# A change to a kernel

A Trainium2 kernel in raw Bass. Each change is traced through the code before it is run; then its result is given, and at the end why.

## The inputs

From the reference program:

~~~python
D_MODEL = 1024
BATCH = 1
SEQ = 512
DEPTH = 1
MIX_WIDTH = D_MODEL
POOL_WIDTH = D_MODEL // 4
POOL_WINDOWS = (2, 4, 8, 16)
POOL_GROUP = POOL_WIDTH // len(POOL_WINDOWS)
HEAD_DIM = 64
ATTN_WIDTH = MIX_WIDTH - POOL_WIDTH
N_HEADS = ATTN_WIDTH // HEAD_DIM
DILATED_CONFIGS = ((128, 1), (512, 4), (2048, 16))
BLOCK = 128
ROPE_THETA = 10000.0
IN_WIDTH = POOL_WIDTH + 3 * ATTN_WIDTH
_FF_RAW = -(-8 * D_MODEL // 3)
D_FF = ((_FF_RAW + 255) // 256) * 256
EPS = 1e-6
CHUNK = 64
Q_BLOCK = 128
H_DIFF = 4
H_FOX = 6
H_CHUNK = 6
N_PREV_CHUNKS = 8
REL_CLIP = 128
D_FF_2 = 2816
CONV_WIDTH = 3
PLE_DIM = 256
NEG_INF = -1e30
W_DIFF = H_DIFF * HEAD_DIM
W_FOX = H_FOX * HEAD_DIM
W_CHUNK = H_CHUNK * HEAD_DIM
MIX_WIDTH_2 = W_DIFF + W_FOX + W_CHUNK
IN_SIZES = (W_DIFF,) * 5 + (W_FOX,) * 3 + (H_FOX,) + (W_CHUNK,) * 3
IN_COLS = sum(IN_SIZES)
IN_SPLITS = tuple(int(c) for c in np.cumsum(IN_SIZES)[:-1])
_drawn_inputs = setup_inputs
def setup_inputs(seed=0):
    out = dict(first_inputs(seed))
    for name, value in second_inputs(seed + 1).items():
        if name != "x":
            out[name + "_2"] = value
    return out
def setup_inputs(seed=0):
    import zlib
    import numpy as np
    out = dict(_drawn_inputs(seed))
    spreads = {}
    factors = {'qk_gain_2': 3.888,
     'lam_params_2': 8.0,
     'subln_gain_2': 5.3,
     'rel_bias_2': 8.0,
     'conv_b_2': 6.306,
     'ln_ple_2': 38.568,
     'ln_ffn_2': 3.699}
    for name, (base, spread) in spreads.items():
        noise = np.random.default_rng([zlib.crc32(name.encode()), seed]).standard_normal(out[name].shape)
        drawn = base * np.exp(spread * noise) if base else spread * noise
        out[name] = __import__('jax').numpy.asarray(drawn.astype(out[name].dtype))
    for name, factor in factors.items():
        out[name] = (out[name] * factor).astype(out[name].dtype)
    return out
~~~

## The kernel

This version passes the check below. Parts that the changes do not touch are left out, as marked.

~~~python
from contextlib import ExitStack
import numpy as np
import concourse.bass as bass
from concourse import mybir
P = 128
S = 512
T = S // P
D = 1024
KB = D // P
FF = 2816
MT = FF // P
HD = 64
# ... lines 13 to 15 left out
RB = 2
CHUNK = KB * CW
QUARTER = CHUNK // 4
KIB = 1024
HALF = 256
# ... lines 21 to 46 left out
STRASSEN = 9
STEPS = 2 * STRASSEN
# ... lines 49 to 59 stand in the diff
    if i < STRASSEN:
        return ("P1", "P5", "P6", "P4")
    return ("P3", "P2", "P7") if i == STEPS - 1 else ("P2", "P3", "P7")
def steps_before(d, i):
    return 7 * STRASSEN * d + 4 * min(i, STRASSEN) + 3 * max(i - STRASSEN, 0)
def part_at(d, i, name):
    return steps_before(d, i) + order_of(d, i).index(name) + 1
def step_end(d, i):
# ... lines 68 to 75 stand in the diff
    shared = d and (i > 0 or k > 2)
    return 5 * STRASSEN * d + 3 * min(i, STRASSEN) + 2 * max(i - STRASSEN, 0) + k - shared
# ... lines 78 to 84 stand in the diff
    return SEVEN * p + (k + 4)
def gate_pieces_done(q, k):
# ... lines 87 to 92 left out
    first = [("post", 0), ("pre", 0), ("post", 1), ("pre", 1), ("hook", 0)]
# ... lines 94 to 113 left out
    return sum(w for _, w in columns(chunk))
# ... lines 115 to 143 left out
    elif kind in ("S", "exp", "N", "T", "E", "PV"):
        k = [i for i, c in enumerate(chunks) if c[0] in ATTENDED and s[1] in maps_of(c)][0]
    elif kind in ("N2", "mix", "T2"):
        k = [i for i, c in enumerate(chunks) if c == ("d", s[1])][0]
    elif kind in ("split", "split_lo", "split_rest"):
# ... lines 149 to 168 left out
        self.at, self.early = {}, early
# ... lines 170 to 180 left out
def mixer_plan(chunks, units, diff_maps, tables, outs, late):
    b = int(diff_maps > 0)
    slots, first = Slots({k for k, chunk in enumerate(chunks) if chunk[0] == "d"}), {}
# ... lines 184 to 190 left out
        first[k] = n
# ... lines 192 to 209 left out
    end = n
# ... lines 211 to 246 left out
    at = -1
    for n, (m, t) in enumerate(units):
        at = max(at + 1, ready[m // 2])
# ... lines 250 to 290 left out
def block1_plan():
# ... lines 292 to 294 left out
    late = [(("out", 0, 2), ("poolmix", 1)), (("out", 0, 3), None), (("out", 1, 2), None), (("out", 1, 3), None)]
    return chunks, units, mixer_plan(chunks, units, 0, {}, (0, 2, 4, 6), late)
def block2_plan():
# ... lines 298 to 305 left out
    late = [(("out", 0, 2), ("mixT", 1)), (("out", 1, 2), ("mixT", 1)), (("out", 0, 3), None), (("out", 1, 3), None)]
# ... lines 307 to 325 left out
def two_blocks_kernel(nc, A, out):
# ... lines 327 to 402 left out
        m.bank, m.returned, given = {}, {}, []
# ... lines 404 to 420 left out
    def down_slot(i):
        assert C_DOWN1 % 2 == C_DOWN2 % 2
        return (C_DOWN1 + i) % 2
# ... lines 424 to 428 left out
    def ring_free(mx, k):
        earlier = [j for j, at_ in mx.ring_at.items() if at_ == mx.ring_at[k] - 2]
# ... lines 431 to 442 left out
        first = (9, 7, 4, 0)[t]
        return slice(first, first + t + 1)
    with ExitStack() as ctx:
        def sb(name, shape, dt=F32):
            return ctx.enter_context(nc.sbuf_tensor(name, shape, dt))
# ... lines 448 to 453 stand in the diff
        w_hi = sb("w_hi", [P, 2, CHUNK], F32R)
# ... lines 455 to 479 left out
        arena_start = nc.sbuf_base - int(arena_kib * KIB)
        ps = ctx.enter_context(nc.psum_tensor("ps", [P, 8, 512], F32))
# ... lines 482 to 487 stand in the diff
        y_scaled = at("y_scaled", 60, [P, 2, D])
# ... lines 489 to 493 left out
        pT = at("pT", 92, [P, RB, S])
# ... lines 495 to 503 left out
        p1, p35, p5 = (at(name, kib, [P, 2, HALF]) for name, kib in (("p1", 88), ("p35", 90), ("p5", 92)))
        t_sums = [at(f"t_sum{i}", 20 + 4 * i, [P, KH, HALF]) for i in range(4)]
        t_hi = [at(f"t_hi{i}", kib, [P, KH, HALF], F32R) for i, kib in enumerate((60, 68, 76))]
        t_lo = [at(f"t_lo{i}", kib, [P, KH, HALF], F32R) for i, kib in enumerate((64, 72, 84))]
        t3_lo = at("t3_lo", 88, [P, KH, HALF], F32R)
        t4_hi = at("t4_hi", 98.5, [P, KH, HALF], F32R)
        t4_lo = [at(f"t4_lo{i}", kib, [P, KH // 2, HALF], F32R) for i, kib in enumerate((96, 106))]
# ... lines 511 to 517 stand in the diff
        mixT = at("mixT", 0, [P, KB, S])
        work = at("work", 16, [P, T, CW])
        vs = at("vs", 20, [P, 3, T, 2, P], F32R)
        out_hi = [[at(f"out_hi{b}{j}", kib, [P, RB, S], F32R) for j, kib in enumerate(((24, 58), (24, 20))[b])] for b in range(2)]
        out_lo = [[at(f"out_lo{b}{j}", kib, [P, RB, S], F32R) for j, kib in enumerate(((66, 62), (28, 36))[b])] for b in range(2)]
# ... lines 523 to 652 left out
        gate_rest = sem("gate_rest")
        t_sum2 = sem("t_sum2")
# ... lines 655 to 661 stand in the diff
        first_sums_lo = sem("first_sums_lo")
        rows_hi = sem("rows_hi")
        rows_lo = sem("rows_lo")
        row_sums = sem("row_sums")
        row_diffs = sem("row_diffs")
        down_part = sem("down_part")
        down_copied = sem("down_copied")
        down_summed = sem("down_summed")
        down_fixed = sem("down_fixed")
# ... lines 671 to 673 left out
        EARLY_PARTS = len(columns(mixers[1].chunks[0]))
        def by_cols(slot):
            return [w[:, slot, :].rearrange("p (k n) -> p k n", k=KB) for w in (w_raw, w_hi, w_lo)]
        def by_rows(slot):
            return [w[:, slot, :].rearrange("p (k n) -> p k n", k=RB) for w in (w_raw, w_hi, w_lo)]
# ... lines 679 to 688 left out
        TOK1, TOK2 = slice(0, HALF), slice(HALF, S)
# ... lines 690 to 767 left out
        def source_rows(src, j):
            at_ = 2 * OUT_ORDER[src[1]][j] if isinstance(src, tuple) else 2 * j
            return (src[0] if isinstance(src, tuple) else src)[:, bass.ds(at_, RB), :]
        def turned_rows(b, t):
            first = 2 * t if b else (4, 2, 4, 6)[t]
            return ps[:, first:first + 2, :].rearrange("p a (k n) -> p (a k) n", n=P)
# ... lines 774 to 790 stand in the diff
            j = i % STRASSEN
            return hid[:, RB * j:RB * j + RB, :]
        def diagonal_rows(i):
            return rows_of_step(i).rearrange("p k (h n) -> p (k h) n", n=HALF)[:, 0:4:3, :]
        def kept(n):
            first = (0, 8)[n]
            return hid[:, first:first + 7:2, TOK2].rearrange("p (a h) n -> p a h n", h=2)
        def halves(row):
            return row.rearrange("p (h n) -> p h n", n=HALF)
        def bank_of(name, a):
            return ps[:, BANKS[name][a], :]
        block = ctx.enter_context(nc.Block())
        @block.sync
        def _(sp):
            def load(c, slot, src, rows=False, first=False):
                if not first:
                    sp.wait_ge(lo_done, 4 * (c - 1))
                dst = (by_rows if rows else by_cols)(slot)[0]
                sp.dma_start(dst, src).then_inc(raw_in[slot], 16)
            def cols(w, col):
                return w.rearrange("(k p) n -> p k n", p=P)[:, :, bass.ds(col, CW)]
            def rows(w):
# ... lines 813 to 834 stand in the diff
                    load(c0 + j, (c0 + j) % 2, rows(w)[c], rows=True)
            def mixed_pairs(w, c0):
# ... lines 837 to 840 left out
                sp.wait_ge(lo_done, 4 * (c0 + 2 * WHOLE - 1))
                for half in range(2):
                    ks = slice(KH * half, KH * half + KH)
                    sp.dma_start(gate[:, ks, :], cols(w, CW * WHOLE)[:, ks, :]).then_inc(raw_gate[half], 16)
                sp.wait_ge(lo_done, 4 * (c0 + 2 * WHOLE))
                sp.dma_start(val, cols(w, CW * WHOLE + FF)).then_inc(raw_val, 16)
                with sp.Fori(1, N_MIXED) as q:
                    for half, (sem_, value) in enumerate(((gate_w_sums, 4 * q), (gate_w_lo, gate_pieces_done(q - 1, 2)))):
                        ks = slice(KH * half, KH * half + KH)
                        sp.wait_ge(sem_, value)
                        sp.dma_start(gate[:, ks, :], cols(w, CW * q + CW * WHOLE)[:, ks, :]).then_inc(raw_gate[half], 16)
                    sp.wait_ge(val_w_lo, 4 * q)
                    sp.dma_start(val, cols(w, CW * q + (CW * WHOLE + FF))).then_inc(raw_val, 16)
            def blocks(gate, up):
# ... lines 855 to 857 left out
                for e, w in enumerate((gate, up)):
                    sp.wait_ge(lo_done, 4 * (C_UP1 + e + 3))
                    sp.dma_start(by_cols((C_UP1 + e) % 2)[0], cols(w, 2 * CW)).then_inc(raw_block[e], 16)
                with sp.Fori(1, N_BLOCK // 2) as i:
                    for e, w in enumerate((gate, up)):
                        sp.wait_ge(piece_lo, round_done(2 * i + (e - 2)))
                        sp.wait_ge(w_sums, 8 * i + (4 * e - 4))
                        sp.dma_start(by_cols((C_UP1 + e) % 2)[0], cols(w, CW * i + 2 * CW)).then_inc(raw_block[e], 16)
            def load_projection(mx, n):
                c, (k, kb0, kbs) = mx.c0 + n, mx.loads[n]
                w = A["w_in_2" if mx.b else "w_in"][0].rearrange("(k p) n -> p k n", p=P)[:, kb0:kb0 + kbs, :]
                dst = projection_weights(mx, n)[0]
                if c >= 2:
                    sp.wait_ge(lo_done, 4 * (c - 1))
                at_ = 0
                for col, wide in columns(mx.chunks[k]):
                    sp.dma_start(dst[:, :, at_:at_ + wide], w[:, :, col:col + wide]).then_inc(raw_in[c % 2], 16)
                    at_ += wide
            def const(dst, src, **kw):
                sp.dma_start(dst, src, **kw).then_inc(const_in, 16)
# ... lines 878 to 921 left out
        def _(pool):
            chain = [0]
            def link(ins):
                chain[0] += 1
                ins.then_inc(pool_chain, 1)
                pool.wait_ge(pool_chain, chain[0])
# ... lines 928 to 959 left out
            def mixer(mx):
                own_n, own_d = mx.cnt.of[mx.steps[0]]["N"], 0
                for s in mx.orders["pool"]:
# ... lines 963 to 1003 left out
                    elif kind in ("widen", "mean", "pool_d"):
                        m = s[1]
                        u, d, spare = pool_u[:, m, :], pool_d[:, m, :], (pool_d[:, 1, :], pool_u[:, 0, :])[m]
                        if kind == "widen":
                            j = s[2]
                            dst, src = (spare, d)[j % 2], (u, spare, d, spare)[j]
# ... lines 1010 to 1029 left out
            def gate_sums(j, first=False):
# ... lines 1031 to 1039 left out
                pool.wait_ge(gate_w_sums, 4 * j + 2)
                pool.tensor_tensor(s4, a12, s2, ALU.subtract).then_inc(gate_w_sums, 1)
# ... lines 1042 to 1066 stand in the diff
                                          down_piece(w_hi, 0, name).bitcast(F32), ALU.subtract)
            def block_sums(j, e, first=False):
# ... lines 1069 to 1117 left out
            sources = []
            for col, wide in columns(mixers[1].chunks[0]):
                sources.append((slice(at_, at_ + wide), w[:, :, col:col + wide]))
                at_ += wide
# ... lines 1122 to 1138 stand in the diff
            for i in range(2):
                pool.dma_start(tables[:, i, :], A["rel_table"][:, i, :]).then_inc(table_in[i], 16)
# ... lines 1141 to 1143 left out
            link(pool.memset(tri[:, :], 1.0))
# ... lines 1145 to 1158 left out
            gate_sums(0, first=True)
            with pool.Fori(1, N_MIXED) as q:
                gate_sums(q)
            pool.wait_ge(gate_part, SEVEN * (N_MIXED - 1) + 1)
            down_sums_of(1, 0)
# ... lines 1164 to 1174 stand in the diff
            def split_hi(c, slot, quarter, free):
                if quarter == 0:
                    act.wait_ge(raw_in[slot], raw_count(c))
                    if free is not None:
                        act.wait_ge(products_done, free)
                q = slice(QUARTER * quarter, QUARTER * quarter + QUARTER)
                act.activation(w_hi[:, slot, q], w_raw[:, slot, q], ACT.Copy).then_inc(hi_done, 1)
            def projection_hi(mx, n, piece):
# ... lines 1183 to 1191 left out
                act.activation(w_hi[:, slot, q], w_raw[:, slot, q], ACT.Copy).then_inc(hi_done, 2 + both)
# ... lines 1193 to 1197 left out
            def norm(b, post, g_y, hooks):
                for kind, t in norm_steps(b):
# ... lines 1200 to 1212 left out
                    elif kind == "turned":
                        act.wait_ge(h_turned, n + 1)
                        for part, done in turned_parts(b, t, half_hi, h_hi_done):
                            act.activation(h_hi[:, part, P * t:P * t + P], turned_rows(b, t)[:, part, :], ACT.Copy)\
                                .then_inc(done, 1)
                    elif kind == "hook" and t < len(hooks):
                        hooks[t]()
            def values_hi(mx, k, t):
                act.wait_ge(products_done, mx.cnt.of["proj", k, 1, t]["product"] + 1)
                if value_pair(mx, k) >= 3:
                    earlier = pair_map(mx, value_pair(mx, k) - 3) + 1
                    act.wait_ge(shared_filled, mx.cnt.of["PV", earlier]["shared"] + 1)
                act.activation(values(mx, k, t)[0], value_columns(t), ACT.Copy).then_inc(v_hi_done, 1)
            def mixer(mx):
                for s in mx.orders["act"]:
# ... lines 1228 to 1239 left out
                    elif kind == "turn":
# ... lines 1241 to 1245 left out
                        for i in range(2):
                            rows = head_rows(i)[0]
                            act.activation(ring[rows, tiles[i], :], ps[rows, bank, :], ACT.Copy,
                                           scale=turn_scale(mx, g, rows)).then_inc(turn_hi_done, 1)
                    elif kind == "copy":
                        tiles, turned = turn_of(mx, s[1], 0)[1], mx.cnt.of["turn", s[1], 0]["turn"]
                        act.wait_ge(turn_hi_done, 2 * (turned + 1))
                        for i in range(2):
                            rows, others = head_rows(i)
# ... lines 1255 to 1282 left out
                    elif kind == "PV":
                        act.wait_ge(shared_filled, of["shared"] + 1)
                        act.activation(tmp[0:HD, :], ps[HD:P, mx.bank[s], :], ACT.Copy).then_inc(pv_low_done, 1)
                    elif kind == "out_rows":
# ... lines 1287 to 1291 left out
                        act.activation(out_hi[mx.b][j][:, k, :], mixT[:, RB * c + k, :], ACT.Copy).then_inc(out_hi_done, 1)
# ... lines 1293 to 1305 left out
                    elif kind == "decay":
                        act.wait_ge(ft_zeroed, 1)
                        act.wait_ge(shared_filled, of["shared"] + 1)
                        act.activation(ft[0:6, :], ps[0:6, mx.bank[s], :], ACT.Copy).then_inc(ft_hi_done, 1)
            def early_negated_hi(half):
                if half == 0:
                    act.wait_ge(early_high, 16 * EARLY_PARTS)
# ... lines 1313 to 1315 left out
            def last_rows(src, j, c0, ready, free, last_free, last_ready=()):
                for s, v in ready:
                    act.wait_ge(s, v)
                sem_, value = free
                act.wait_ge(sem_, value)
                act.activation(st_hi[:, 0, :, :], source_rows(src, j), ACT.Copy).then_inc(st_hi_done, 1)
                for t in range(T):
                    split_hi(c0, c0 % 2, t, None)
                sem_, value = last_free
                act.wait_ge(sem_, value)
                for s, v in last_ready:
                    act.wait_ge(s, v)
                act.activation(st_hi[:, 1, :, 0:P], source_rows(src, j + 1)[:, :, 0:P], ACT.Copy).then_inc(last_rows_hi, 1)
                for t in range(T):
                    split_hi(c0 + 1, (c0 + 1) % 2, t, None)
# ... lines 1331 to 1342 stand in the diff
                    act.wait_ge(hid_done, MT * d + RB * (i % STRASSEN) + RB)
                    src = diagonal_rows(i) if i < STRASSEN else rows_of_step(i)[:, 1:2, TOK1]
                elif i < STRASSEN:
                    act.wait_ge(row_sums, STRASSEN * d + i + 1)
                    src = halves(rows_of_step(i)[:, 0, :])
                else:
                    act.wait_ge(row_diffs, STRASSEN * d + i - STRASSEN + 1)
                    src = row_diff[:, i % 2, :, :]
                if i >= 2:
                    act.wait_ge(down_part, quarters_free(d, i, A_QUARTER, range(first, end)))
                act.activation(row_quarters(st_hi, i, first, end), src, ACT.Copy).then_inc(rows_hi, 1)
            def first_copied(d):
                act.wait_ge(down_part, part_at(d, STRASSEN - 1, "P1"))
                for a in range(2):
# ... lines 1357 to 1362 stand in the diff
                    for sem_, value in slot_free[0:1]:
                        act.wait_ge(sem_, value)
                    down_high(d, i, "B11")
                    rows_high(d, i, 0)
                    for sem_, value in slot_free[1:2]:
                        act.wait_ge(sem_, value)
                    down_high(d, i, "T1")
                    down_high(d, i, "T2")
                    rows_high(d, i, 1)
                    for sem_, value in slot_free[2:3]:
                        act.wait_ge(sem_, value)
                    down_high(d, i, "T4")
                for i in range(STRASSEN, STEPS):
                    down_high(d, i, "B2")
                    rows_high(d, i, 0)
                    down_high(d, i, "T3")
                    rows_high(d, i, 1)
# ... lines 1380 to 1393 left out
            def block_swiglu():
                def hi(name, e):
                    act.activation(piece(w_hi, name, e), piece_source(name, e), ACT.Copy).then_inc(piece_hi, 1)
                def turned_hi(n):
                    act.activation(turned_sum(n)[0], t_sums[n - 1][:, :, :], ACT.Copy).then_inc(t_hi_done, 1)
                def copy(dst, name, e):
                    act.activation(dst[:, e, :], acc(name, e), ACT.Copy).then_inc(part_copied, 1)
# ... lines 1401 to 1447 left out
                def period(p, e, last=False):
# ... lines 1449 to 1470 left out
                    hi("S3", 1 - e)
                    if last:
                        rows_high(0, 0, 1)
                    act.wait_ge(part_done, parts_done(p, 5))
                    if last:
                        down_high(0, 0, "T2")
                    else:
                        hi("A12", e)
                    if e == 0:
                        act.wait_ge(sum_done, sums_read(p, 2))
                        act.activation(late_gate, late_gate, ACT.Silu)
                    act.wait_ge(part_done, parts_done(p, 6))
                    copy(p35, "B", 1 - e)
                    if last:
                        down_high(0, 0, "T4")
                    else:
                        act.wait_ge(w_sums, 4 * p + 11)
                        hi("S4", e)
                    act.wait_ge(part_done, parts_done(p, 7))
                    if e == 0:
# ... lines 1491 to 1499 left out
            def conv_swiglu(c0, g0, hid0):
                def tap(dst, m, src, col, sem_):
                    act.activation(dst[:, m, :], src, ACT.Identity, bias=conv_cols[:, 3, bass.ds(col, 1)],
                                   scale=conv_cols[:, 2, bass.ds(col, 1)]).then_inc(sem_, 1)
# ... lines 1504 to 1506 left out
                def hi(name):
                    act.activation(gate_piece(w_hi, name), gate_source(name), ACT.Copy).then_inc(gate_w_hi, 1)
# ... lines 1509 to 1511 left out
                def turned_hi(n):
                    act.wait_ge(t_sum2, n)
                    act.activation(t4_hi[:, :, :] if n == 4 else turned_sum2(n)[0], t_sums[n - 1][:, :, :], ACT.Copy).then_inc(t_hi_done2, 1)
                def copy(dst, name, e):
                    act.activation(dst[:, :], gate_acc(name, e), ACT.Copy).then_inc(gate_copied, 1)
                def whole_pair(i):
                    for q in range(4 if i else 0):
                        split_hi(2 * i + (c0 + 1), (c0 + 1) % 2, q, 4 * i + g0)
                    if i == 0:
                        act.wait_ge(small_turned, 1)
                        act.activation(pT[:, :, :], ps[:, 4:6, :], ACT.Copy).then_inc(pT_done, 1)
# ... lines 1523 to 1624 left out
                q = N_MIXED - 1
                mixed_pair(q, 1, last=True)
                act.wait_ge(gate_part, SEVEN * q + 7)
                act.activation(ps[:, 1, TOK1], gate_acc("A", 1), ACT.Copy).then_inc(gate_rest, 1)
                second_tap(q, q + WHOLE)
                down_high(1, 0, "T2")
                down_high(1, 0, "T4")
                second_value(q, q + WHOLE)
                silu(q + WHOLE, 1)
            def first_square(t):
                act.wait_ge(x_in[t], 16)
                mean_square(x[:, t, :], x_ss[:, t:t + 1]).then_inc(x_squared, 1)
                squared[1] += 1
            def first_high(t, half):
                act.wait_ge(h_turned if half else half_turned, t + 1)
                act.activation(h_hi[:, features(half), P * t:P * t + P], turned_rows(0, t)[:, features(half), :], ACT.Copy)\
# ... lines 1641 to 1698 left out
        def _(dve):
            chain = [0]
            def link(ins):
                chain[0] += 1
                ins.then_inc(dve_chain, 1)
                dve.wait_ge(dve_chain, chain[0])
# ... lines 1705 to 1769 left out
            def rows_of_projection(mx, s):
# ... lines 1771 to 1794 left out
                else:
# ... lines 1796 to 1799 left out
                    ins = dve.tensor_tensor(heads_of(work[:, t, :]), heads_of(bank[:, 0:CW]),
# ... lines 1801 to 1807 left out
            def lower_parts(mx, s, of):
# ... lines 1809 to 1811 left out
                for i, tile in enumerate(tiles):
                    rows, others = head_rows(i)
                    dve.wait_ge(turn_hi_done, 2 * of["turn"] + i + 1)
                    low = ring[others, tile, :] if key else ring[rows, tile + 2, :]
                    ins = dve.scalar_tensor_tensor(out=low, in0=ps[rows, bank, :],
# ... lines 1817 to 1825 left out
            def combine(mx, pair):
                bank = ps[:, mx.bank["PVd", pair], :].rearrange("p (n d) -> p n d", d=HD)
                dve.wait_ge(od_squared, pair + 1)
                sums = den_d[:, 2 * T * pair:2 * T * pair + 2 * T]
# ... lines 1830 to 1854 left out
                dve.tensor_tensor_reduce(out=prob[:, u % NPROB, 0:kn], in0=ps[:, mx.bank["S", m, t], 0:kn], in1=table, scale=-1.0,
                                         scalar=BIG, op0=ALU.add, op1=ALU.min, accum_out=neg_max[:, u % 8:u % 8 + 1])\
# ... lines 1857 to 1943 left out
            def last_rows(src, j, c0, st0, stage, d=None):
# ... lines 1945 to 1956 left out
                if d is not None:
                    add_kept(d, "P3", 1)
# ... lines 1959 to 1961 left out
                if d is not None:
# ... lines 1963 to 1978 stand in the diff
                    src = diagonal_rows(i) if i < STRASSEN else rows_of_step(i)[:, 1:2, TOK1]
                else:
                    src = halves(rows_of_step(i)[:, 0, :]) if i < STRASSEN else row_diff[:, i % 2, :, :]
                dve.wait_ge(rows_hi, rows_at(d, i, k + 1))
                dve.tensor_tensor(row_quarters(st_lo, i, first, end), src, row_quarters(st_hi, i, first, end).bitcast(F32),
# ... lines 1984 to 2001 stand in the diff
                        for a in range(2):
                            dve.tensor_tensor(first_two[:, a, :], bank_of("P6", a), first_copy[:, a, :], ALU.add)\
# ... lines 2004 to 2010 stand in the diff
                    rows_low(d, i, 1)
# ... lines 2012 to 2018 stand in the diff
                    dve.tensor_tensor(piece(w_lo, name, e), piece_source(name, e), piece(w_hi, name, e).bitcast(F32),
# ... lines 2020 to 2024 left out
                def token_sum(n):
                    dst = by_tiles(t_sums[n - 1][:, :, :])
                    if n == 2:
                        dve.wait_ge(t_sum, 1)
                        dve.tensor_tensor(dst, unsplit(1), by_tiles(t_sums[0][:, :, :]), ALU.subtract).then_inc(t_sum, 1)
# ... lines 2030 to 2157 left out
            def conv_swiglu(c0, g0):
# ... lines 2159 to 2186 left out
                def turned_lo(n):
                    dve.wait_ge(t_hi_done2, n)
                    if n == 4:
                        for i, low in enumerate(t4_lo):
                            ks = slice(2 * i, 2 * i + 2)
                            ins = dve.tensor_tensor(low[:, :, :], t_sums[3][:, ks, :], t4_hi[:, ks, :].bitcast(F32), ALU.subtract)
# ... lines 2193 to 2196 left out
                def token_sum(n):
                    t = t_sums[n - 1][:, :, :]
                    b11, b12, b21, b22 = ([tokens_of(h, half, tok).bitcast(F32) for h in (h_hi, h_lo)]
# ... lines 2200 to 2205 left out
                    ins = dve.tensor_tensor(t, t, more[1], ALU.add)
                    if len(less) > 1:
                        link(ins)
                        ins = dve.tensor_tensor(t, t, less[1], ALU.subtract)
# ... lines 2210 to 2359 left out
        def _(pe):
# ... lines 2361 to 2389 left out
            def own_bank(mx, s):
                if mx.returned[s]:
                    sem_, value = mx.returned[s]
# ... lines 2393 to 2434 left out
            def mixer(mx):
                for s in mx.orders["pe"]:
# ... lines 2437 to 2471 left out
                    elif kind == "poolproj":
                        k, m, part = s[1:]
# ... lines 2474 to 2679 left out
            def part(bank, name, e, rows_hi, rows_lo, first, count, weights=None):
# ... lines 2681 to 2870 left out
~~~

## The check

Each version is built for the chip and then run in the instruction-level simulator with its race detector on. The run must end, and the outputs must be finite and agree with the reference within bounds. A version can fail by a data race, a semaphore race, a deadlock, NaN or inf, wrong values, a read of memory that it has not written, or a refusal by the build. The simulator fills memory that was never written with NaN and refuses most reads of bytes that still belong to an earlier tile.

## Change 1, to the kernel above

~~~diff
--- before.py
+++ after.py
@@ -49,11 +49,13 @@
 PLAIN = MT // RB - STRASSEN
 LEFT, RIGHT = slice(0, 512), slice(512, 1024)
 BANKS = {"P1": (0, 2), "P2": (0, 2), "P6": (1, 3), "P3": (1, 3), "P5": (4, 6), "P7": (4, 6), "P4": (5, 7)}
-W_QUARTER = {"P1": 0, "P5": 1, "P6": 2, "P4": 3, "P2": 0, "P3": 1, "P7": 2}
+SUMMED = 4
+W_QUARTER = {"P1": 0, "P5": 1, "P6": 3, "P4": 2, "P2": 0, "P3": 1, "P7": 2}
 A_QUARTER = {"P1": 0, "P4": 1, "P6": 2, "P5": 3, "P2": 0, "P3": 1, "P7": 2}
 W_LOW = {"P1": 1, "P5": 2, "P6": 3, "P4": 3, "P2": 1, "P3": 1, "P7": 2}
 A_LOW = {"P1": 1, "P4": 1, "P5": 2, "P6": 2, "P2": 1, "P3": 2, "P7": 2}
-W_PIECES = {"B11": (0, 1), "T1": (1, 2), "T2": (2, 3), "T4": (3, 4), "T24": (2, 4), "B2": (0, 2), "T3": (2, 3)}
+W_PIECES = {"B11": (0, 1), "T1": (1, 2), "T2": (3, 4), "T4": (2, 3), "BT": (0, 2), "T24": (2, 4), "B2": (0, 2), "T3": (2, 3)}
+SUMS_OF = {"T1": 1, "BT": 1, "T2": 2, "T4": 3, "T24": 3, "T3": 1}
 def order_of(d, i):
     if i == 0:
         return (("P5", "P4", "P6", "P1"), ("P5", "P1", "P4", "P6"))[d]
@@ -68,8 +70,18 @@
     return steps_before(d, i + 1)
 def quarters_free(d, i, table, quarters):
     return max(part_at(d, i - 2, name) for name in order_of(d, i - 2) if table[name] in quarters)
+def down_place(i):
+    return (1, 0, 2, 3, 4, 5)[(i - 1) % 6] if i else 0
+def before_in_place(i):
+    earlier = [n for n in range(i) if down_place(n) == down_place(i)]
+    return earlier[-1] if earlier else None
 def weight_sums_at(d, i, k):
-    return 4 * STRASSEN * d + 3 * min(i, STRASSEN) + max(i - STRASSEN, 0) + k
+    return 3 * SUMMED * d + 3 * i + k
+def added_at(d, i, k):
+    def sums(n):
+        return 0 if n < SUMMED else 3 if n < STRASSEN else 1
+    same = [n for n in range(STEPS) if down_place(n) == down_place(i)]
+    return 16 * (d * sum(sums(n) for n in same) + sum(sums(n) for n in same if n < i) + k)
 def weights_hi_at(d, i, k):
     return 6 * STRASSEN * d + 4 * min(i, STRASSEN) + 2 * max(i - STRASSEN, 0) + k
 def weights_lo_at(d, i, k):
@@ -78,7 +90,8 @@
 def rows_at(d, i, k):
     return 2 * STEPS * d + 2 * i + k
 def raw_at(d, i):
-    return 16 * sum(1 if n < STRASSEN else 2 for e in range(d + 1) for n in range(i % 2, i + 1 if e == d else STEPS, 2))
+    same = [n for n in range(STEPS) if down_place(n) == down_place(i)]
+    return 16 * sum(1 if n < STRASSEN else 2 for e in range(d + 1) for n in same if e < d or n <= i)
 def round_done(j, k=SEVEN):
     return SEVEN * j + (k - 2)
 def parts_done(p, k):
@@ -448,6 +461,7 @@
         def sem(name):
             return ctx.enter_context(nc.semaphore(name))
         x = sb("x", [P, T, D])
+        h_start = nc.sbuf_base
         h_hi = sb("h_hi", [P, KB, S], F32R)
         h_lo = sb("h_lo", [P, KB, S], F32R)
         w_raw = sb("w_raw", [P, 2, CHUNK])
@@ -482,6 +496,7 @@
         def at(name, kib, shape, dt=F32):
             assert kib * KIB + int(np.prod(shape[1:])) * 4 <= arena_kib * KIB, name
             return nc.alloc_sbuf_tensor_at(name, shape, dt, offset=arena_start + int(kib * KIB))
+        h_raw = nc.alloc_sbuf_tensor_at("h_raw", [P, 4, 4, 512], F32, offset=h_start)
         hid = at("hid", 0, [P, MT, S])
         st_hi = at("st_hi", 44, [P, 2, RB, S], F32R)
         st_lo = at("st_lo", 52, [P, 2, RB, S], F32R)
@@ -511,7 +526,6 @@
         first_late_hi = at("first_late_hi", 36, [P, 2, KH, P], F32R)
         first_late_lo = at("first_late_lo", 40, [P, 2, KH, P], F32R)
         gate_p1, gate_p35, gate_p5 = (at(f"gate_p{n}", kib, [P, HALF]) for n, kib in ((1, 48), (35, 49), (5, 50)))
-        t_sum_w = [at(f"t_sum_w{i}", kib, [P, 3, 512]) for i, kib in enumerate((60, 68))]
         first_two = at("first_two", 74, [P, 2, 512])
         first_copy = at("first_copy", 78, [P, 2, 512])
         row_diff = at("row_diff", 104, [P, 2, 2, HALF])
@@ -655,7 +669,8 @@
         t_hi_done2 = sem("t_hi_done2")
         t_lo_done2 = sem("t_lo_done2")
         t_sum = sem("t_sum")
-        down_raw = [sem("down_raw0"), sem("down_raw1")]
+        down_raw = [sem(f"down_raw{n}") for n in range(6)]
+        down_added = [sem(f"down_added{n}") for n in range(6)]
         down_sums = sem("down_sums")
         down_hi = sem("down_hi")
         down_lo = sem("down_lo")
@@ -774,17 +789,18 @@
         def features(half):
             return slice(KH * half, KH * half + KH)
         def down_raw_of(i):
-            return by_rows(down_slot(i))[0]
+            n = down_place(i)
+            if n < 2:
+                return w_raw[:, down_slot(n), :].rearrange("p (k n) -> p k n", n=512)
+            return h_raw[:, n - 2, :, :]
+        def weight_sum_ready(d, i, k):
+            return (down_sums, weight_sums_at(d, i, k)) if i < SUMMED else (down_added[down_place(i)], added_at(d, i, k))
         def down_piece(w, i, name):
             first, end = W_PIECES[name]
             return w[:, down_slot(i), 512 * first:512 * end]
         def down_source(i, name):
-            if name == "B11":
-                return down_raw_of(i)[:, 0, LEFT]
-            if name == "B2":
-                return down_raw_of(i)[:, 1, :]
-            first, end = {"T1": (0, 1), "T2": (1, 2), "T4": (2, 3), "T24": (1, 3), "T3": (0, 1)}[name]
-            return t_sum_w[i % 2][:, first:end, :].rearrange("p k n -> p (k n)")
+            first, end = W_PIECES[name]
+            return down_raw_of(i)[:, first:end, :].rearrange("p k n -> p (k n)")
         def row_quarters(st, i, first, end):
             return st[:, i % 2, :, :].rearrange("p k (h n) -> p (k h) n", n=HALF)[:, first:end, :]
         def rows_of_step(i):
@@ -813,22 +829,25 @@
                 return w.rearrange("(j k p) n -> j p k n", p=P, k=RB)
             def down_loads(w, d, c0, slots_free):
                 for i in range(STEPS):
-                    src = rows(w)[i % STRASSEN]
+                    src, earlier = rows(w)[i % STRASSEN], before_in_place(i)
                     if i < 2:
                         for sem_, value in slots_free[i]:
                             sp.wait_ge(sem_, value)
+                    elif earlier is None:
+                        sp.wait_ge(down_part, part_at(d, 0, "P6"))
                     else:
-                        sp.wait_ge(down_sums, weight_sums_at(d, i - 1, 0))
-                        sp.wait_ge(down_lo, weights_lo_at(d, i - 2, 1))
-                    dst, done = down_raw_of(i), down_raw[down_slot(i)]
+                        sp.wait_ge(down_lo, weights_lo_at(d, earlier + 1, 0))
+                        if d and not earlier:
+                            sp.wait_ge(first_sums_lo, 1)
+                    dst, done = down_raw_of(i), down_raw[down_place(i)]
                     if i < STRASSEN:
-                        sp.dma_start(dst, src).then_inc(done, 16)
+                        sp.dma_start(dst.rearrange("p (k h) n -> p k (h n)", k=RB), src).then_inc(done, 16)
                     else:
-                        sp.dma_start(dst[:, 1, :], src[:, 1, :]).then_inc(done, 16)
-                        sp.dma_start(dst[:, 0, RIGHT], src[:, 0, RIGHT]).then_inc(done, 16)
+                        sp.dma_start(dst[:, 0:2, :].rearrange("p h n -> p (h n)"), src[:, 1, :]).then_inc(done, 16)
+                        sp.dma_start(dst[:, 2, :], src[:, 0, RIGHT]).then_inc(done, 16)
                 for n in range(PLAIN):
-                    sp.wait_ge(down_sums, weight_sums_at(d, STEPS - PLAIN + n + 1, 0))
-                    sp.wait_ge(down_lo, weights_lo_at(d, STEPS - PLAIN + n, 1))
+                    last = max(i for i in range(STEPS) if down_place(i) == n)
+                    sp.wait_ge(down_lo, weights_lo_at(d, last + 1, 0))
                     load(c0 + n, (c0 + n) % 2, rows(w)[STRASSEN + n], rows=True)
             def out_chunks(w, c0, b):
                 for j, c in enumerate(OUT_ORDER[b]):
@@ -1042,25 +1061,25 @@
                 pool.wait_ge(gate_w_lo, SEVEN * j + 2)
                 pool.tensor_tensor(s3, a11, a21, ALU.subtract).then_inc(gate_w_sums, 1)
             def down_sums_of(d, i):
-                t, raw = t_sum_w[i % 2], down_raw_of(i)
-                b11, b12, b21, b22 = raw[:, 0, LEFT], raw[:, 0, RIGHT], raw[:, 1, LEFT], raw[:, 1, RIGHT]
-                pool.wait_ge(down_raw[down_slot(i)], raw_at(d, i))
-                if i >= 2:
-                    pool.wait_ge(down_lo, weights_lo_at(d, i - 1, 0))
-                if i < STRASSEN:
-                    pool.tensor_tensor(t[:, 0, :], b12, b11, ALU.subtract).then_inc(down_sums, 1)
-                    pool.wait_ge(down_sums, weight_sums_at(d, i, 1))
-                    pool.tensor_tensor(t[:, 1, :], b22, t[:, 0, :], ALU.subtract).then_inc(down_sums, 1)
-                    pool.wait_ge(down_sums, weight_sums_at(d, i, 2))
-                    pool.tensor_tensor(t[:, 2, :], t[:, 1, :], b21, ALU.subtract).then_inc(down_sums, 1)
-                    return
-                pool.tensor_tensor(t[:, 0, :], b22, b12, ALU.subtract).then_inc(down_sums, 1)
-                pool.wait_ge(row_sums, STRASSEN * d + i - STRASSEN + 1)
-                if i >= STRASSEN + 2:
-                    pool.wait_ge(rows_lo, rows_at(d, i - 2, 2))
-                rows = rows_of_step(i)
-                pool.tensor_tensor(row_diff[:, i % 2, :, :], halves(rows[:, 1, :]), rows[:, 0:1, TOK1].to_broadcast([P, 2, HALF]),
-                                   ALU.subtract).then_inc(row_diffs, 1)
+                raw = down_raw_of(i)
+                pool.wait_ge(down_raw[down_place(i)], raw_at(d, i))
+                pool.tensor_tensor(raw[:, 1, :], raw[:, 1, :], raw[:, 0, :], ALU.add).then_inc(down_sums, 1)
+                pool.wait_ge(down_sums, weight_sums_at(d, i, 1))
+                pool.tensor_tensor(raw[:, 3, :], raw[:, 3, :], raw[:, 1, :], ALU.add).then_inc(down_sums, 1)
+                pool.wait_ge(down_sums, weight_sums_at(d, i, 2))
+                pool.tensor_tensor(raw[:, 2, :], raw[:, 2, :], raw[:, 3, :], ALU.add).then_inc(down_sums, 1)
+            def down_added_to(d, i, k):
+                raw, n = down_raw_of(i), down_place(i)
+                dst, src = ((1, 0), (3, 1), (2, 3))[k] if i < STRASSEN else (2, 1)
+                if k == 0:
+                    pool.wait_ge(down_raw[n], raw_at(d, i))
+                else:
+                    pool.wait_ge(down_added[n], added_at(d, i, k))
+                pool.dma_start(raw[:, dst, :], raw[:, src, :], accum_op=ALU.add).then_inc(down_added[n], 16)
+            def down_additions(d, i):
+                for n, k in ((i - 2, 2), (i - 1, 1), (i, 0)):
+                    if SUMMED <= n < STEPS and (n < STRASSEN or k == 0):
+                        down_added_to(d, n, k)
             def first_sums_low(name, count):
                 pool.wait_ge(down_hi, weights_hi_at(1, 0, count))
                 return pool.tensor_tensor(down_piece(w_lo, 0, name), down_source(0, name),
@@ -1122,17 +1141,19 @@
             pool.wait_ge(part_done, parts_done(N_BLOCK - 2, 2))
             down_sums_of(0, 0)
             pool.wait_ge(part_done, parts_done(N_BLOCK - 1, 1))
-            for i in range(1, STEPS):
+            for i in range(1, SUMMED):
                 down_sums_of(0, i)
-                if 3 <= i < 3 + EARLY_PARTS:
-                    part, src = sources[i - 3]
-                    if i == 3:
+            for i in range(SUMMED, STEPS):
+                down_additions(0, i)
+                if 5 <= i < 5 + EARLY_PARTS:
+                    part, src = sources[i - 5]
+                    if i == 5:
                         pool.wait_ge(hid_done, MT)
                         pool.wait_ge(down_part, step_end(0, 0))
                     pool.dma_start(early_hi[:, :, part], src).then_inc(early_high, 16)
-                if 12 <= i < 12 + EARLY_PARTS:
-                    part, src = sources[i - 12]
-                    if i == 12:
+                if 13 <= i < 13 + EARLY_PARTS:
+                    part, src = sources[i - 13]
+                    if i == 13:
                         pool.wait_ge(early_negated, 2)
                     pool.dma_start(early_lo[:, :, part], src, accum_op=ALU.add).then_inc(early_low, 16)
             norm(2, True)
@@ -1164,11 +1185,13 @@
             first_sums_low("T2", 3)
             first_sums_low("T4", 4).then_inc(first_sums_lo, 1)
             pool.wait_ge(gate_part, SEVEN * (N_MIXED - 1) + 5)
-            for i in range(1, STEPS):
+            for i in range(1, SUMMED):
                 down_sums_of(1, i)
                 if i == 2:
                     pool.wait_ge(gate_part, SEVEN * N_MIXED)
                     gain(6, gain_pre[:, :], "ln_ple_2")
+            for i in range(SUMMED, STEPS):
+                down_additions(1, i)
             norm(4, False)
         @block.scalar
         def _(act):
@@ -1331,12 +1354,14 @@
                 act.activation(st_hi[:, 1, :, P:S], source_rows(src, j + 1)[:, :, P:S], ACT.Copy).then_inc(st_hi_done, 1)
             def down_high(d, i, name):
                 if name in ("B11", "B2"):
-                    act.wait_ge(down_raw[down_slot(i)], raw_at(d, i))
+                    act.wait_ge(down_raw[down_place(i)], raw_at(d, i))
                 else:
-                    act.wait_ge(down_sums, weight_sums_at(d, i, {"T1": 1, "T2": 2, "T4": 3, "T3": 1}[name]))
+                    sem_, value = weight_sum_ready(d, i, SUMS_OF[name])
+                    act.wait_ge(sem_, value)
                 if i >= 2:
                     act.wait_ge(down_part, quarters_free(d, i, W_QUARTER, range(*W_PIECES[name])))
-                act.activation(down_piece(w_hi, i, name), down_source(i, name), ACT.Copy).then_inc(down_hi, 1)
+                act.activation(down_piece(w_hi, i, name), down_source(i, name), ACT.Copy)\
+                    .then_inc(down_hi, 2 if name in ("BT", "T24") else 1)
             def rows_high(d, i, k):
                 first, end = ((0, 2), (2, 4))[k] if i < STRASSEN else ((0, 1), (1, 3))[k]
                 if k == 0:
@@ -1357,6 +1382,12 @@
                     act.activation(first_copy[:, a, :], bank_of("P1", a), ACT.Copy).then_inc(down_copied, 1)
             def down_steps(d):
                 for i in range(1, STRASSEN):
+                    if i >= 2:
+                        down_high(d, i, "BT")
+                        rows_high(d, i, 0)
+                        rows_high(d, i, 1)
+                        down_high(d, i, "T24")
+                        continue
                     slot_free = {(0, 1): ((part_done, parts_done(N_BLOCK - 1, 1)), (part_done, parts_done(N_BLOCK - 1, 2)),
                                           (part_done, parts_done(N_BLOCK - 1, 3))),
                                  (1, 1): ((val_part, 2 * N_MIXED),) * 3}.get((d, i), ())
@@ -1963,16 +1994,16 @@
                     dve.wait_ge(down_part, part_at(d, STEPS - 1, "P7"))
                     for a in range(2):
                         seven = halves(bank_of("P7", a))
-                        dve.tensor_tensor(halves(bank_of("P4", a)), seven, kept(0)[:, a], ALU.add)
-                        dve.tensor_tensor(seven, seven, kept(1)[:, a], ALU.add).then_inc(down_fixed, 1)
+                        dve.tensor_tensor(halves(bank_of("P4", a)), seven, kept(0)[:, a], ALU.subtract)
+                        dve.tensor_tensor(seven, kept(1)[:, a], seven, ALU.subtract).then_inc(down_fixed, 1)
             def add_kept(d, name, a):
                 dve.wait_ge(down_part, part_at(d, STEPS - 1, name))
                 bank = halves(bank_of(name, a))
-                dve.tensor_tensor(bank, bank, kept(0)[:, a], ALU.add).then_inc(down_fixed, 1)
+                dve.tensor_tensor(bank, bank, kept(0)[:, a], ALU.subtract).then_inc(down_fixed, 1)
             def down_low(d, i, name):
-                dve.wait_ge(down_hi, weights_hi_at(d, i, {"B11": 1, "T1": 2, "T24": 4, "B2": 1, "T3": 2}[name]))
+                dve.wait_ge(down_hi, weights_hi_at(d, i, {"B11": 1, "T1": 2, "BT": 2, "T24": 4, "B2": 1, "T3": 2}[name]))
                 dve.tensor_tensor(down_piece(w_lo, i, name), down_source(i, name), down_piece(w_hi, i, name).bitcast(F32),
-                                  ALU.subtract).then_inc(down_lo, 1)
+                                  ALU.subtract).then_inc(down_lo, 2 if name == "BT" else 1)
             def rows_low(d, i, k):
                 first, end = ((0, 2), (2, 4))[k] if i < STRASSEN else ((0, 1), (1, 3))[k]
                 if k == 0:
@@ -1984,18 +2015,30 @@
                                   ALU.subtract).then_inc(rows_lo, 1)
             def rows_summed(d, i):
                 early, late = rows_of_step(i)[:, 0, TOK1], rows_of_step(i)[:, 0, TOK2]
-                link(dve.tensor_tensor(late, late, rows_of_step(i)[:, 1, TOK2], ALU.add))
+                link(dve.tensor_tensor(late, late, rows_of_step(i)[:, 1, TOK2], ALU.subtract))
                 dve.tensor_tensor(early, late, early, ALU.subtract).then_inc(row_sums, 1)
+            def rows_added(d, i):
+                rows = rows_of_step(i)
+                if i >= STRASSEN + 2:
+                    dve.wait_ge(rows_lo, rows_at(d, i - 2, 2))
+                dve.tensor_tensor(row_diff[:, i % 2, :, :], halves(rows[:, 1, :]), rows[:, 0:1, TOK1].to_broadcast([P, 2, HALF]),
+                                  ALU.add).then_inc(row_diffs, 1)
             def down_steps(d, start):
                 for i in range(start, STRASSEN):
-                    down_low(d, i, "B11")
+                    down_low(d, i, "BT" if i >= 2 else "B11")
                     rows_low(d, i, 0)
                     rows_summed(d, i)
-                    down_low(d, i, "T1")
+                    if i < 2:
+                        down_low(d, i, "T1")
                     rows_low(d, i, 1)
                     down_low(d, i, "T24")
                 for i in range(STRASSEN, STEPS):
+                    if i == STRASSEN:
+                        dve.wait_ge(row_sums, STRASSEN * d + STRASSEN)
+                        rows_added(d, i)
                     down_low(d, i, "B2")
+                    if i + 1 < STEPS:
+                        rows_added(d, i + 1)
                     if i == STRASSEN + 1:
                         dve.wait_ge(down_part, part_at(d, STRASSEN - 1, "P6"))
                         dve.wait_ge(down_copied, 2 * d + 2)
@@ -2004,7 +2047,7 @@
                                 .then_inc(down_summed, 1)
                         for a in range(2):
                             dve.wait_ge(down_summed, 4 * d + 1 + a)
-                            dve.tensor_tensor(kept(0)[:, a], halves(bank_of("P5", a)), halves(first_two[:, a, :]), ALU.add)\
+                            dve.tensor_tensor(kept(0)[:, a], halves(first_two[:, a, :]), halves(bank_of("P5", a)), ALU.subtract)\
                                 .then_inc(down_summed, 1)
                     rows_low(d, i, 0)
                     down_low(d, i, "T3")
@@ -2012,7 +2055,7 @@
                     if i == STRASSEN + 2:
                         dve.wait_ge(down_part, part_at(d, STRASSEN - 1, "P4"))
                         for a in range(2):
-                            dve.tensor_tensor(kept(1)[:, a], halves(first_two[:, a, :]), halves(bank_of("P4", a)), ALU.subtract)
+                            dve.tensor_tensor(kept(1)[:, a], halves(first_two[:, a, :]), halves(bank_of("P4", a)), ALU.add)
             def block_swiglu():
                 def lo(name, e, count):
                     dve.wait_ge(piece_hi, count)
~~~

### Trace

1. Hunks in order.
- Tables: P6 and P4 swap weight quarters (3 and 2). `W_PIECES` gains `BT`; `SUMS_OF` and `SUMMED = 4` are new.
- Counters: `down_place`, `before_in_place` and `added_at` are new; `weight_sums_at` and `raw_at` are changed.
- Buffers: `h_raw` (32 KiB) is laid over `h_hi`/`h_lo`; `t_sum_w` is removed.
- Semaphores: six `down_raw` and six `down_added`.
- SP loads rotate over six places. Pool sums become in place, by tensor ops for i<4 and by accumulating DMAs after.
- Act uses `BT`/`T24` with double increments, DVE a double increment for `BT` alone. `row_diff` moves from Pool to DVE, and signs change in the rows and in the recombination.

2. Do the new signs give the same product? The weights become T1=b11+b12, T2=b22+b11+b12 and T4=b21+T2. Late steps give T3=b12+b22, because `dst[:, 0:2]` holds b21,b22 and quarter 2 holds b12. The rows are S1=a21-a22 and S2=S1-a11. `rows_added` gives a12+S2 and a22+S2.
This is Winograd's form with a12, a22, b12, b21 negated and column 2 of the output negated. With U=P1+P6, the computed P5, P4, P3, P7 all carry a minus. The true C12 is P3+P5-U, C22 is P7+P5-U, C21 is U+P4-P7, and C11 is P1+P2.

3. Do the DVE lines match? `kept(0)` = first_two-P5 = U-P5, and `add_kept` makes P3-kept0 = C12. P4's bank gets P7-kept0 = C22. `kept(1)` = first_two+P4, and `kept(1) - seven` = C21. Expanding C22 as a check: (a22+S2)(b12+b22) + S1(b11+b12) - a11b11 - S2(b11+b12+b22) = a22(b12+b22) + (S1-S2)(b11+b12) - a11b11 = a22(b12+b22) + a11b12. The expected value is a21b12+a22b22.

4. That last line lost a term. S2·T3 - S2·T2 = -S2·b11, not -S2(b11+b12). The correct sum is a22b12 + a22b22 + S1b11 + S1b12 - a11b11 - S2b11. Since S1-S2=a11, the b11 terms cancel. What remains is a22b12+a22b22+(a21-a22)b12 = a21b12+a22b22, as required.
C21: a11b11+S2T2+a22T4-(a22+S2)(b12+b22) = a11b11+S2b11+a22b21+a22b11 = a21b11+a22b21, correct.
C12: (a12+S2)b22+S1(b11+b12)-a11b11-S2(b11+b12+b22) = a12b22+a11b12, correct.
Each operation has at most one PSUM input, as the Trainium skill's PSUM page requires.

5. Do the operand slots agree? P6 (S2·T2) uses weight quarter 3, which is `raw[:, 3]`=T2. P4 uses 2=T4. The late P2,P3,P7 use 0=b21, 1=b22, 2=T3. `down_piece` and `down_source` share `W_PIECES`, so w_hi and w_lo follow raw. PE's waits are in left-out lines. `W_LOW` is 3 for both P6 and P4, which covers the single T24 low and so both highs.

6. Place map: 0:{0,2,8,14}, 1:{1,7,13}, 2:{3,9,15}, 3:{4,10,16}, 4:{5,11,17}, 5:{6,12}. Raw counts on place 0, d=0: steps 0,2,8 give 16,32,48, and step 14 gives 80 with its two DMAs. d=1 step 0 gives 96. `raw_at` yields these. Can a later load's increments meet an earlier wait? The reload waits for `weights_lo_at(d, earlier + 1, 0)`, and lows follow highs, which follow the raw wait. No.

7. `down_added` on place 0: steps 0 and 2 add none, step 8 adds 3, step 14 adds 1, total 4. `added_at(0,8,3)`=48, `added_at(0,14,1)`=64, `added_at(1,8,1)`=80. Each addition in a place waits for the full count of the previous one, so no two DMAs share a partial count. That meets the skill's DMA warning about accumulating beside another access. k=0 waits for the raw load, and later k wait for the previous addition.

8. Readers against in-place writers. BT reads quarters 0 and 1 after addition 1; additions 2 and 3 write 3 and 2. T24 waits for count 3. A late B2 reads 0,1 while the DMA writes 2 from 1. For tensor sums, B11 reads quarter 0, which is never written. T2 reads 3 after sum 2, and T4 reads 2 after sum 3. No overlap of a read with a write remains.

9. High and low counts. For i<2 the highs are 1+1+1+1; for i≥2 they are 2+2; late they are 1+1, so 54 per d. Lows are 3, or BT's 2 plus 1, so 45 for d=0. In d=1 step 0, Pool makes T24's lows and `shared` subtracts one. SP's extra `first_sums_lo` wait covers place 0's reload at i=2. `quarters_free` for BT covers quarters 0,1, for T24 2,3, and for T3 at i=9,10 quarter 2=P4. The same quarter is overwritten each time.

10. Cycles? Pool at i=7 issues (5,2),(6,1),(7,0); raw 7 needs the lows of step 1. At i=9 it needs step 3's lows, which use tensor sums. At i=10, step 4's lows need additions finished at i=6. At i=14, step 8's additions end at i=10. At i=17, step 11's one addition is at i=11. All come earlier. The early parts moved to 5 and 13. Where Act calls `early_negated_hi` is left out. Pool formerly stopped at 12 after sum 12 and now stops at 13 after addition 13, which supplies Act more, not less. Early-high issue at i=5..8 needs loads whose lows reach only step 2.

11. `row_diff` on DVE: at i=9 the wait `row_sums` = 9d+9 covers every S2. `rows_added(11)` runs in step 10 and waits for rows_lo of step 9, already issued by DVE itself. Slot reuse is closed, since rows_low follows rows_high. Do the kept writes touch what it reads? They take row 0 TOK2, while `rows_added` reads row 1 and row 0 TOK1. No.

12. `h_raw` over `h_hi`/`h_lo`: `h_start` is taken just before h_hi, and 4·4·512·4 = 32 KiB equals 16+16. Loads 3 to 6 wait for P6 of step 0. Matmuls complete in program order (TensorE page), so every earlier h read is done if all swiglu products stand before P6. PE's order is left out. Act's last period splits T2 and T4 after parts 5 and 6, and `slot_free` fits products being issued first. The next h write follows the norm after all parts, so after every raw read.

13. PLAIN loads: the last steps in places 0 and 1 are 14 and 13. The waits are lows of (15,0) and (14,0), so raw is free. w_hi reuse keeps its own waits. Accumulation is issued from GpSimd without a cast, which the DMA page allows. Ten semaphores are added; the total cannot be formed.

14. No fault was found in the printed lines. The riskiest access is the DMA load of step 3 into `h_raw` over h, closed by `sp.wait_ge(down_part, part_at(d, 0, "P6"))` provided PE's unseen order puts all h readers earlier. The forecast is a pass, with a data race there as the main remaining doubt.

Verdict before the run: it passes the check (chance of passing: 77 in 100).

### Result

The version failed with a data race.

~~~text
RaceCondition: Single-core race (core 0)
WRITE(w_hi) without proper synchronization with prior op READ(w_hi) which is PE instruction #2986, but this WRITE is only synchronized with PE instructions through #2984.
Prior Instruction I-10211 :  PE Matmult out=[dt.float32@ps_set+512:[[4096, 128], [1, 256]]] in=[dt.float32r@h_lo_set+2304:[[4096, 128], [1, 256]], dt.float32r@w_hi_set+3584:[[4096, 128], [1, 128]]] start_tensor_calc=False stop_tensor_calc=False tile_size=(128, 128) tile_position=(0, 0) 
Current Instruction I-2520 : ACT Activation wait:S[down_sums]>=2 out=[dt.float32r@w_hi_set+3584:[[4096, 128], [1, 512]]] in=[dt.float32@w_raw_set+3584:[[4096, 128], [1, 512]], 0, 1, 0] func=ActivationFunctionType.Copy  update:S[down_hi]++1
~~~

## Trying a fix

The message names Act's `w_hi` write at element 3584 (slot 1, quarter 3) with wait `down_sums>=2`: `down_high(0, 0, "T2")`. PE instruction 2986 still reads that quarter; the write is ordered only through 2984. In `period` this split follows `parts_done(p, 5)`, while T4 follows `parts_done(p, 6)`. The new `W_PIECES` moves T2 to quarter 3 and T4 to quarter 2, but the calls kept their order, so T2 lands one part early. The next step's `slot_free` has the same slip: T2 follows part 2 and T4 part 3. In-place sums need the new quarters, so a repair must free quarter 3 before T2. Exchanging the calls at both places keeps each quarter's old wait.

~~~diff
--- before.py
+++ after.py
@@ -1399,9 +1399,9 @@
                         act.wait_ge(sem_, value)
                     down_high(d, i, "T1")
-                    down_high(d, i, "T2")
+                    down_high(d, i, "T4")
                     rows_high(d, i, 1)
                     for sem_, value in slot_free[2:3]:
                         act.wait_ge(sem_, value)
-                    down_high(d, i, "T4")
+                    down_high(d, i, "T2")
                 for i in range(STRASSEN, STEPS):
                     down_high(d, i, "B2")
@@ -1505,5 +1505,5 @@
                     act.wait_ge(part_done, parts_done(p, 5))
                     if last:
-                        down_high(0, 0, "T2")
+                        down_high(0, 0, "T4")
                     else:
                         hi("A12", e)
@@ -1514,5 +1514,5 @@
                     copy(p35, "B", 1 - e)
                     if last:
-                        down_high(0, 0, "T4")
+                        down_high(0, 0, "T2")
                     else:
                         act.wait_ge(w_sums, 4 * p + 11)
~~~

Quarter 2 is again written after the earlier product and quarter 3 after the later one, in both slots. `down_hi` still gains four per step, and the T24 low waits for all four, so its order is unaffected. The first of the two splits now waits for sum 3, which Pool makes without needing that split. The main doubts are unseen PE waits and a later race over `h_raw` that this fault hid; a pass remains likelier. Chance of passing: 73 in 100.

The patched version passed the check.

The run confirms that exchanging the T2 and T4 splits cures the fault by restoring each quarter's old wait (not run on a chip). The `down_steps` exchange was not tested alone. In both places the earlier split now waits for the third weight sum instead of the second; the change is otherwise kept. The d=1 step 0 splits both follow `SEVEN * q + 7`, so no other printed place needs mending.

## Why change 1 failed

The rule is in the overview page of the Trainium skill: engines are ordered only by semaphores, and unsynchronised access to the same memory is a real hazard. Before the change, T2 wrote quarter 2 behind the fifth part and T4 wrote quarter 3 behind the sixth, so each hand-placed wait matched the bytes that its split overwrote. TensorE's reads by part stand in left-out lines: the message shows one read of quarter 3 that the fifth part's wait does not cover, and that the sixth part's wait is enough is inferred from the runs that passed. On a chip the early split could overwrite weights that TensorE has yet to read.

The trace in hindsight. Step 12 went wrong: "Act's last period splits T2 and T4 after parts 5 and 6, and `slot_free` fits products being issued first." It used those waits only to judge `h_raw` and never asked which quarter each piece now overwrites.

Step 5 checked that each piece's quarter, source and `W_LOW` agree, but not when the new quarter is free to be written. Step 9 checked `quarters_free`, which guards only `i >= 2`. Steps 0 and 1 rest on hand-placed waits, and there the unchanged lines had to be read against the new table. Step 14's "No fault was found in the printed lines" records that miss, as the moved pieces and the unchanged calls with their waits are printed, and its forecast of a pass was wrong. Its main doubt, the load into `h_raw`, is unchanged in the patched version, and no race was reported there.

To carry over. When a table moves a piece to another quarter of a shared buffer, check every hand-placed wait before a write of that piece against the last reader of its new bytes, especially for first steps that the computed guard skips.
